# A change to a kernel

A Trainium2 kernel in raw Bass. Each change is traced through the code before it is run; then its result is given, and at the end why.

## The inputs

From the reference program:

~~~python
D_MODEL = 1024
BATCH = 1
SEQ = 512
DEPTH = 2
CONV_WIDTH = D_MODEL
CONV_K = 3
HEAD_DIM = 64
V_HEAD_DIM = 2 * HEAD_DIM
N_DIFF_HEADS = D_MODEL // V_HEAD_DIM
QK_WIDTH = N_DIFF_HEADS * 2 * HEAD_DIM
ATTN_WIDTH = N_DIFF_HEADS * V_HEAD_DIM
ROT_DIM = HEAD_DIM // 4
ROPE_THETA = 500000.0
Q_BLOCK = 128
D_FF = ((8 * D_MODEL // 3 + 255) // 256) * 256
NORM_EPS = 1e-6
N_BRANCHES = 2
IN_WIDTH = 3 * CONV_WIDTH + 2 * QK_WIDTH + ATTN_WIDTH + N_BRANCHES * D_MODEL
kernel_name = "hybrid_gated_conv_diffattn_macaron_encoder"
_drawn_inputs = setup_inputs
def setup_inputs(seed: int = 0) -> dict:
    key = jax.random.key(seed)
    ks = jax.random.split(key, 14)
    nrm = jax.random.normal
    D = D_MODEL
    return {
        "x": nrm(ks[0], (BATCH, SEQ, D), jnp.float32),
        "w_in": nrm(ks[1], (DEPTH, D, IN_WIDTH), jnp.float32) * D ** -0.5,
        "b_gate": nrm(ks[2], (DEPTH, N_BRANCHES * D), jnp.float32) * 0.01,
        "conv_w": nrm(ks[3], (DEPTH, CONV_K, CONV_WIDTH), jnp.float32) * CONV_K ** -0.5,
        "w_conv_out": nrm(ks[4], (DEPTH, CONV_WIDTH, D), jnp.float32) * CONV_WIDTH ** -0.5,
        "w_attn_out": nrm(ks[5], (DEPTH, ATTN_WIDTH, D), jnp.float32) * ATTN_WIDTH ** -0.5,
        "lam_vec": nrm(ks[6], (DEPTH, 4, HEAD_DIM), jnp.float32) * 0.1,
        "subln_w": 1.0 + 0.02 * nrm(ks[7], (DEPTH, V_HEAD_DIM), jnp.float32),
        "w_o": nrm(ks[8], (DEPTH, D, D), jnp.float32) * D ** -0.5,
        "ffn1_w13": nrm(ks[9], (DEPTH, D, 2 * D_FF), jnp.float32) * D ** -0.5,
        "ffn1_w2": nrm(ks[10], (DEPTH, D_FF, D), jnp.float32) * D_FF ** -0.5,
        "ffn2_w13": nrm(ks[11], (DEPTH, D, 2 * D_FF), jnp.float32) * D ** -0.5,
        "ffn2_w2": nrm(ks[12], (DEPTH, D_FF, D), jnp.float32) * D_FF ** -0.5,
        "norm_w": 1.0 + 0.02 * nrm(ks[13], (DEPTH, 6, D), jnp.float32),
    }
def setup_inputs(seed=0):
    import zlib
    import numpy as np
    out = dict(_drawn_inputs(seed))
    spreads = {}
    factors = {'b_gate': 8.0, 'subln_w': 3.994}
    for name, (base, spread) in spreads.items():
        noise = np.random.default_rng([zlib.crc32(name.encode()), seed]).standard_normal(out[name].shape)
        drawn = base * np.exp(spread * noise) if base else spread * noise
        out[name] = __import__('jax').numpy.asarray(drawn.astype(out[name].dtype))
    for name, factor in factors.items():
        out[name] = (out[name] * factor).astype(out[name].dtype)
    return out
~~~

## The kernel

This version passes the check below. Parts that the changes do not touch are left out, as marked.

~~~python
import math
import numpy as np
import concourse.bass as bass
from concourse import mybir
from contextlib import ExitStack
DEPTH = 2
D = 1024
T = 512
DFF = 2816
HEADS = 8
P = 128
KT = D // P
FT = DFF // P
UP = FT // 2
TT = T // P
# ... lines 16 to 18 left out
STAGE = 2048
FFN = 2 * UP + UP
PAIRS = HEADS // 2
ATT = 6
MIX = ATT * PAIRS + 4 * 4 + 4
STAGES = 2 * FFN + MIX
M0 = FFN
GC0 = M0 + ATT * PAIRS
CO0 = GC0 + 4
AO0 = CO0 + 4
GA0 = AO0 + 4
WO0 = GA0 + 4
F20 = M0 + MIX
# ... lines 32 to 37 stand in the diff
    f32, f32r, i32 = mybir.dt.float32, mybir.dt.float32r, mybir.dt.int32
    ALU, ACT, AX = mybir.AluOpType, mybir.ActivationFunctionType, mybir.AxisListType
    ds = bass.ds
    with ExitStack() as ctx:
        def sb(name, shape, dt=f32):
            return ctx.enter_context(nc.sbuf_tensor(name, shape, dt))
        def sem(name):
            return ctx.enter_context(nc.semaphore(name))
# ... lines 46 to 48 left out
        yw = sb("yw", [P, KT, T])
        hid = sb("hid", [P, FT, T])
        raw = sb("raw", [P, 2, STAGE])
        wh = sb("wh", [P, 2, STAGE], f32r)
        wl = sb("wl", [P, 2, STAGE], f32r)
# ... lines 54 to 59 left out
        vh = sb("vh", [P, TT, 2, P], f32r)
        vl = sb("vl", [P, TT, 2, P], f32r)
        cosT = sb("cosT", [P, T])
        sinT = sb("sinT", [P, T])
# ... lines 64 to 70 stand in the diff
        bg = sb("bg", [P, DEPTH, 2, KT])
        cw = sb("cw", [P, DEPTH, 3, KT])
        sub = sb("sub", [P, DEPTH])
        lamc = sb("lamc", [P, 2, DEPTH])
        nlam = sb("nlam", [P, DEPTH])
        lsum = sb("lsum", [P, 2 * DEPTH])
        lexp = sb("lexp", [P, 2 * DEPTH])
        rv = sb("rv", [P, TT])
        rt = sb("rt", [P, TT])
        ry = sb("ry", [P, TT])
# ... lines 81 to 84 left out
        rtall = sb("rtall", [P, TT])
        gz, th, uz = yw[:, 0:2, :], yw[:, 2:4, :], yw[:, 4:6, :]
        zq, zk, shuf = yw[:, 0:2, :], yw[:, 2:4, :], yw[:, 4:6, :]
        pm = yw[:, 6:8, :]
        convb = hid[:, 18:20, :]
        att = hid[:, 16:18, :]
        cu = hid[:, 20:22, :]
        gatez = hid[:, 16:18, :]
        gateth = hid[:, 18:20, :]
# ... lines 94 to 107 stand in the diff
        y_scaled, co_read, ao_read = sem("y_scaled"), sem("co_read"), sem("ao_read")
        z_ready, q_hi, qk_lo = sem("z_ready"), sem("q_hi"), sem("qk_lo")
        v_hi, v_lo = sem("v_hi"), sem("v_lo")
# ... lines 111 to 117 stand in the diff
        N_CONST = 10
# ... lines 119 to 126 stand in the diff
                    .then_inc(w_loaded[slot], 16)
            def wide_src(w, L, col):
                return w[L, :, ds(col, 256)].rearrange("(k p) c -> p k c", p=P)
            def deep_src(w, L, row):
                return w[L, ds(row, 2 * P), :].rearrange("(k p) c -> p k c", p=P)
            def ffn(L, s0, w13, w2):
                a = s0 % 2
                with sp.Fori(0, UP) as i:
                    load(L, s0 + i * 2, a, wide_src(w13, L, i * 256))
                    load(L, s0 + i * 2 + 1, 1 - a, wide_src(w13, L, i * 256 + DFF))
                s1 = s0 + 2 * UP
                with sp.Fori(0, UP // 2) as i:
# ... lines 139 to 141 left out
            def four(L, s0, src):
                for n in range(4):
                    load(L, s0 + n, (s0 + n) % 2, src(n))
            with sp.Fori(0, DEPTH) as L:
                ffn(L, 0, ffn1_w13, ffn1_w2)
                with sp.Fori(0, PAIRS) as i:
                    for n, first in enumerate((3 * D, 4 * D, 5 * D, 0, D, 2 * D)):
                        load(L, M0 + i * ATT + n, (M0 + n) % 2, wide_src(w_in, L, i * 256 + first))
                four(L, GC0, lambda n: wide_src(w_in, L, 6 * D + n * 256))
                four(L, CO0, lambda n: deep_src(w_conv_out, L, n * 2 * P))
                four(L, AO0, lambda n: deep_src(w_attn_out, L, n * 2 * P))
                four(L, GA0, lambda n: wide_src(w_in, L, 7 * D + n * 256))
# ... lines 154 to 160 stand in the diff
        def _(pool):
# ... lines 162 to 184 stand in the diff
                    act.wait_ge(w_used, L * STAGES + s - 1)
                for q, v in ready:
                    act.wait_ge(q, v)
# ... lines 188 to 210 stand in the diff
                a = s0 % 2
                G = (L * 2 + w) * UP
                pre(L, n)
                def step(i, s, last, first=False):
# ... lines 215 to 217 left out
                    if first:
# ... lines 219 to 222 left out
                step(0, s0, False, first=True)
                with act.Fori(1, UP - 1) as i:
                    step(i, s0 + i * 2, False)
                step(UP - 1, s0 + 2 * (UP - 1), True)
                s1 = s0 + 2 * UP
                with act.Fori(0, (UP - 3) // 2) as i:
# ... lines 229 to 239 stand in the diff
                split(L, 0, 0, first=True)
                split(L, 1, 1, first=True)
                ffn(L, 0, 0, 0)
                split(L, M0, 1)
                post(L, 0)
                split(L, M0 + 1, 0)
                pre(L, 1)
                def qk(A, hh):
                    act.wait_ge(z_ready, A * 2 + 2)
                    if hh:
                        act.wait_ge(s_ready, A * 8 + 4)
                    act.activation(qh[:, :], zq[:, hh, :], ACT.Copy)
                    act.activation(kh[0:HD, 0, :], zk[0:HD, hh, :], ACT.Copy)
                    act.activation(kh[HD:P, 1, :], zk[HD:P, hh, :], ACT.Copy).then_inc(q_hi, 1)
                def softmax(A, j):
                    act.wait_ge(s_max, A * 8 + j + 1)
                    for c in range(2):
                        act.activation(pm[:, c, :], PS[:, SC + c, :], ACT.Exp, bias=nmx[:, j % 2, c:c + 1], scale=SCALE,
                                       accum_out=psums[:, j % 2, c:c + 1]).then_inc(s_exp, 1)
                def a_evac(A, j):
                    act.wait_ge(a_tr, A * 8 + j + 1)
                    if j % 4 == 0:
                        act.wait_ge(pv, A * 2 + j // 4 + CREDIT)
                    act.activation(aT[:, 0, :, (j % 4) * P:(j % 4 + 1) * P],
                                   PS[:, TR, :].rearrange("p (k q) -> p k q", q=P), ACT.Copy).then_inc(a_hi, 1)
                def v_split(i, s):
                    act.wait_ge(w_used, L * STAGES + s + 1)
                    for t in range(TT):
                        ins = act.activation(vh[:, t, :, :], PS[:, t // 2, (t % 2) * 256:(t % 2 + 1) * 256]
                                             .rearrange("p (h d) -> p h d", d=P), ACT.Copy, scale=rtall[:, t:t + 1])
                    ins.then_inc(v_hi, 1)
                def o_evac(A, i, hh):
                    act.wait_ge(pv, A * 2 + hh + 1 + CREDIT)
                    act.activation(sq[:, 1, :], PS[:, OB, :], ACT.Square)
                    act.activation(hid[:, ds(i * 2 + 8 + hh, 1), :], PS[:, OB, :].unsqueeze(1), ACT.Copy).then_inc(o_sq, 1)
# ... lines 275 to 314 left out
                def gate(n, g, t, dst):
                    act.wait_ge(gate_z, L * 8 + 4 * g + t + 1)
                    for j in range(2):
                        ins = act.activation(dst[:, j, :], gatez[:, j, :], ACT.Tanh, scale=0.5,
                                             bias=bg[:, ds(L, 1), g, 2 * t + j])
                    ins.then_inc(gate_th, 1)
# ... lines 321 to 326 left out
                for t in range(4):
                    if t < 2:
                        split(L, CO0 + t + 2, (CO0 + t) % 2, hid[:, 2 * t + 4:2 * t + 6, :], [(conv_done, L * PAIRS + t + 3)])
                    else:
                        split(L, CO0 + t + 2, (CO0 + t) % 2, hid[:, 2 * t + 4:2 * t + 6, :], [(o_done, L * HEADS + 2 * t - 2 + CREDIT)])
                for t in range(2):
                    split(L, AO0 + t + 2, (AO0 + t) % 2, hid[:, 2 * t + 12:2 * t + 14, :], [(o_done, L * HEADS + 2 * t + 6 + CREDIT)])
                split(L, AO0 + 4, AO0 % 2)
                for m in range(KT):
                    act.wait_ge(y_ready, L * (5 * KT) + 2 * KT + m + 1)
                    act.activation(hid[:, 8 + m, :], PS[:, m, :], ACT.Copy, scale=0.5).then_inc(ao_read, 1)
# ... lines 338 to 344 left out
                for t in range(3):
                    if t < 2:
                        split(L, WO0 + t + 2, (WO0 + t) % 2, hid[:, 2 * t + 4:2 * t + 6, :], [(m_ready, L * 4 + t + 3)])
                    else:
                        split(L, F20, F20 % 2)
                post(L, 1)
                split(L, F20 + 1, (F20 + 1) % 2)
                ffn(L, 1, F20, 2)
# ... lines 353 to 361 stand in the diff
                pe.matmul(PS[:, bank, :], hi, xlo, start=False, stop=False)
                return pe.matmul(PS[:, bank, :], lo, xhi, start=False, stop=stop)
            def wide_ops(L, s, slot, ordinal, banks, norm=None):
                def step(k, j):
                    def run():
                        if k == 0 and j == 0:
                            pe.wait_ge(w_lo, L * STAGES + s + (RAW_CREDIT + 1))
                            pe.wait_ge(wide_read, L * WIDE + ordinal + (READ_CREDIT - 1))
                        if norm is not None and j == 0:
                            pe.wait_ge(xw_ready, L * (3 * KT) + norm * KT + k + 1)
                        mm = product(banks + j, slot, k * 256 + j * P, xh[:, k, :], xl[:, k, :], k == 0, k == KT - 1)
                        if k == KT - 1 and j == 1:
                            mm.then_inc(w_used, 1)
                    return run
                return [step(k, j) for k in range(KT) for j in range(2)]
            def wide_stage(*a, **kw):
# ... lines 378 to 395 stand in the diff
                    ops.pop(0)()
                    ops.pop(0)()
                for k in range(KT):
                    go(a)
# ... lines 400 to 407 left out
            def deep_stage(L, s, slot, first, last, bank_free=None, y=None):
                pe.wait_ge(w_lo, L * STAGES + s + (RAW_CREDIT + 1))
                for m in (list(range(KT)) if last or bank_free is None else [4, 5, 6, 7, 0, 1, 2, 3]):
                    if bank_free is not None:
                        bank_free(m)
                    for kk in range(2):
                        mm = product(m, slot, kk * D + m * P, jit[:, slot, 0, kk, :], jit[:, slot, 1, kk, :],
                                     first and kk == 0, last and kk == 1)
                    if last:
                        mm.then_inc(y_ready, 1)
                if last:
                    pe.drain()
                    pe.sem_inc(w_used, 1)
                else:
                    mm.then_inc(w_used, 1)
# ... lines 423 to 440 left out
            with pe.Fori(0, DEPTH) as L:
# ... lines 442 to 445 left out
                def v_ops(L, s, slot, ordinal):
                    def step(t, k0):
                        def run():
                            if t == 0 and k0 == 0:
                                pe.wait_ge(w_lo, L * STAGES + s + (RAW_CREDIT + 1))
                                pe.wait_ge(wide_read, L * WIDE + ordinal + (READ_CREDIT - 1))
                            o = PS[:, t // 2, (t % 2) * 256:(t % 2 + 1) * 256]
                            for k in (k0, k0 + 1):
# ... lines 454 to 456 left out
                                mm = pe.matmul(o, xl[:, k, t * P:(t + 1) * P], hi, start=False, stop=(k == KT - 1))
                            if t == TT - 1 and k0 == KT - 2:
                                mm.then_inc(w_used, 1)
                        return run
                    return [step(t, k0) for t in range(TT) for k0 in range(0, KT, 2)]
                def stage_ops(i, n):
                    s, slot, o = M0 + i * ATT + n, (M0 + n) % 2, o0 + i * ATT + n
# ... lines 464 to 467 left out
                def scores(A, j):
                    hh, qt = j // 4, j % 4
                    if qt == 0:
                        pe.wait_ge(qk_lo, A * 2 + hh + 1)
                    pe.wait_ge(s_exp, A * 16 + 2 * j + CREDIT)
                    q = slice(qt * P, (qt + 1) * P)
                    for c in range(2):
                        pe.matmul(PS[:, SC + c, :], qh[:, q], kh[:, c, :], start=True, stop=False)
                        pe.matmul(PS[:, SC + c, :], qh[:, q], kl[:, c, :], start=False, stop=False)
                        mm = pe.matmul(PS[:, SC + c, :], ql[:, q], kh[:, c, :], start=False, stop=True)
                    mm.then_inc(s_ready, 1)
                def a_transpose(A, j):
                    pe.wait_ge(a_ready, A * 8 + j + 1)
                    pe.wait_ge(a_lo, A * 8 + j + CREDIT)
                    for kt in range(TT):
                        mm = pe.transpose(PS[:, TR, kt * P:(kt + 1) * P], att[:, j % 2, kt * P:(kt + 1) * P], ident[:, :])
                    mm.then_inc(a_tr, 1)
                def values(A, hh):
                    pe.wait_ge(a_lo, A * 8 + 4 * hh + 4 + CREDIT)
                    pe.wait_ge(v_lo, A + 1)
                    pe.wait_ge(o_done, A * 2 + hh + CREDIT)
                    for kt in range(TT):
                        pe.matmul(PS[:, OB, :], vh[:, kt, hh, :], aT[:, 0, kt, :], start=(kt == 0), stop=False)
                        pe.matmul(PS[:, OB, :], vh[:, kt, hh, :], aT[:, 1, kt, :], start=False, stop=False)
                        mm = pe.matmul(PS[:, OB, :], vl[:, kt, hh, :], aT[:, 0, kt, :], start=False, stop=(kt == TT - 1))
                    mm.then_inc(pv, 1)
                def out_stat(A, hh):
                    pe.wait_ge(o_sq, A * 2 + hh + 1)
                    for t in range(TT):
# ... lines 497 to 504 stand in the diff
                    for j in range(8):
                        scores(A, j)
                        work(flow, 6)
                        if j == 5:
# ... lines 509 to 515 left out
                def tail(i, flow):
                    A = L * PAIRS + i
# ... lines 518 to 533 left out
                for t in range(4):
                    def gates_read(m):
                        if m == 0:
                            pe.wait_ge(wide_read, L * WIDE + o1 + 4 + READ_CREDIT)
                        if m == 4:
                            pe.wait_ge(o_done, L * HEADS + HEADS + CREDIT)
# ... lines 540 to 553 left out
                norm_wide(L, 3)
                ffn(L, F20, o1 + 8, 2)
        @block.vector
        def _(dve):
# ... lines 558 to 569 stand in the diff
            dve.tensor_tensor(sub[:, :], sub[:, :], lamc[:, 1, :], ALU.mult)
            lv = lamv.rearrange("p (l a b d) -> p (l a) b d", l=DEPTH, a=2, b=2)
            prod = hid[:, 1, 0:DEPTH * 2 * HD].rearrange("p (l d) -> p l d", d=HD)
            dve.tensor_tensor(prod, lv[:, :, 0, :], lv[:, :, 1, :], ALU.mult)
            dve.drain()
            dve.tensor_reduce(lsum[:, :], prod, AX.X, ALU.add).then_inc(lam_sum, 1)
            dve.wait_ge(lam_exp, 1)
            le = lexp[:, :].rearrange("p (l a) -> p l a", a=2)
            dve.tensor_tensor(nlam[:, :], le[:, :, 1], le[:, :, 0], ALU.subtract)
            dve.drain()
            dve.tensor_tensor(nlam[:, :], nlam[:, :], lamc[:, 0, :], ALU.subtract).then_inc(params, 1)
            dve.drain()
            def rsqrt(bank_cols, count, done):
                dve.tensor_scalar(rv[:, :], bank_cols, 1.0 / count, EPS, ALU.mult, ALU.add)
                dve.drain()
# ... lines 585 to 602 stand in the diff
                dve.tensor_tensor(wl[:, slot, :], raw[:, slot, :], wh[:, slot, :].bitcast(f32), ALU.subtract).then_inc(w_lo, 1)
            def x_lo(L, n, k):
# ... lines 605 to 628 stand in the diff
                dve.tensor_tensor(dst, PS[:, bank:bank + 2, :], rows(rpre[:, :]), ALU.mult).then_inc(done, 1)
            def used(L, s):
                dve.wait_ge(w_used, L * STAGES + s + 1)
# ... lines 632 to 639 stand in the diff
                    scaled(gz, 0, wide_read)
                    dve.drain()
                    dve.sem_inc(gz_ready, 1)
                    if not first:
# ... lines 644 to 648 left out
                    dve.scalar_tensor_tensor(out=gz, in0=th, scalar=1.0, in1=gz, op0=ALU.add, op1=ALU.mult)
                    dve.drain()
                    dve.scalar_tensor_tensor(out=hid[:, ds(i * 2, 2), :], in0=gz, scalar=0.5, in1=uz,
                                             op0=ALU.mult, op1=ALU.mult).then_inc(h_ready, 1)
                    dve.drain()
                step(0, s0, False, first=True)
                with dve.Fori(1, UP - 1) as i:
                    step(i, s0 + i * 2, False)
                step(UP - 1, s0 + 2 * (UP - 1), True)
                s1 = s0 + 2 * UP
                with dve.Fori(0, (UP - 3) // 2) as i:
                    split(L, s1 + i * 2 + 2, a, hid[:, ds(i * 4 + 4, 2), :])
# ... lines 661 to 676 stand in the diff
                    dve.tensor_tensor(shuf, shuf, rows(sinT[:, :]), ALU.mult)
                    dve.tensor_tensor(z, z, rows(cosT[:, :]), ALU.mult)
                    dve.drain()
                    dve.tensor_tensor(z, z, shuf, ALU.add).then_inc(z_ready, 1)
                    dve.drain()
                def qk(A, hh):
                    dve.wait_ge(q_hi, A * 2 + hh + 1)
                    dve.tensor_tensor(ql[:, :], zq[:, hh, :], qh[:, :].bitcast(f32), ALU.subtract)
                    dve.tensor_tensor(kl[0:HD, 0, :], zk[0:HD, hh, :], kh[0:HD, 0, :].bitcast(f32), ALU.subtract)
                    dve.tensor_tensor(kl[HD:P, 1, :], zk[HD:P, hh, :], kh[HD:P, 1, :].bitcast(f32), ALU.subtract) \
                       .then_inc(qk_lo, 1)
                def row_max(A, j):
                    dve.wait_ge(s_ready, A * 8 + j + 1)
                    dve.tensor_reduce(mx[:, :], PS[:, SC:SC + 2, :], AX.X, ALU.max)
                    dve.drain()
                    dve.tensor_scalar(nmx[:, j % 2, :], mx[:, :], -SCALE, None, ALU.mult).then_inc(s_max, 1)
                def combine(A, j):
                    dve.wait_ge(s_exp, A * 16 + 2 * j + 2 + CREDIT)
                    dve.reciprocal(rsum[:, :], psums[:, j % 2, :])
                    dve.drain()
                    if j >= 2:
                        dve.wait_ge(a_tr, A * 8 + j - 1)
                    dve.tensor_scalar(att[:, j % 2, :], pm[:, 1, :], rsum[:, 1:2], nlam[:, ds(L, 1)], ALU.mult, ALU.mult)
                    dve.drain()
                    dve.scalar_tensor_tensor(out=att[:, j % 2, :], in0=pm[:, 0, :], scalar=rsum[:, 0:1], in1=att[:, j % 2, :],
                                             op0=ALU.mult, op1=ALU.add).then_inc(a_ready, 1)
                def a_evac(A, j):
                    dve.wait_ge(a_hi, A * 8 + j + 1)
                    sl = slice((j % 4) * P, (j % 4 + 1) * P)
                    dve.tensor_tensor(aT[:, 1, :, sl], PS[:, TR, :].rearrange("p (k q) -> p k q", q=P),
                                      aT[:, 0, :, sl].bitcast(f32), ALU.subtract).then_inc(a_lo, 1)
                def v_split(A):
                    dve.wait_ge(v_hi, A + 1)
                    for t in range(TT):
                        ins = dve.scalar_tensor_tensor(
                            out=vl[:, t, :, :], in0=PS[:, t // 2, (t % 2) * 256:(t % 2 + 1) * 256].rearrange("p (h d) -> p h d", d=P),
                            scalar=rtall[:, t:t + 1], in1=vh[:, t, :, :].bitcast(f32), op0=ALU.mult, op1=ALU.subtract)
# ... lines 714 to 720 stand in the diff
                    dve.scalar_tensor_tensor(out=o, in0=o, scalar=sub[:, ds(L, 1)], in1=PS[:, OB, :].unsqueeze(1),
                                             op0=ALU.mult, op1=ALU.mult).then_inc(o_done, 1)
                def conv(i):
                    yc2 = hid[:, ds(i * 2, 2), :]
                    dve.tensor_tensor(cu, cu, yc2, ALU.mult)
                    dve.drain()
                    for n in (1, 0, 2):
                        for hh in range(2):
                            w3 = cw[:, ds(L, 1), n, ds(i * 2 + hh, 1)]
                            u = cu[:, hh:hh + 1, :]
                            yc = hid[:, ds(i * 2 + hh, 1), :]
                            if n == 1:
                                dve.tensor_scalar(yc, u, w3, None, ALU.mult)
                                continue
                            to, of = (slice(1, T), slice(0, T - 1)) if n == 0 else (slice(0, T - 1), slice(1, T))
                            dve.scalar_tensor_tensor(out=yc[:, :, to], in0=u[:, :, of], scalar=w3, in1=yc[:, :, to],
                                                     op0=ALU.mult, op1=ALU.add)
                        dve.drain()
                    dve.tensor_tensor(yc2, yc2, convb, ALU.mult).then_inc(conv_done, 1)
                    dve.drain()
                def qkv(i, first=False):
# ... lines 742 to 758 stand in the diff
                    combine(A, 0)
                    row_max(A, 1)
                    combine(A, 1)
# ... lines 762 to 767 left out
                    qk(A, 1)
                    used(L, s)
                    scaled(convb, 2, wide_read)
# ... lines 771 to 777 stand in the diff
                    row_max(A, 6)
                    a_evac(A, 4)
                    combine(A, 6)
                    used(L, s + 1)
                    scaled(hid[:, ds(i * 2, 2), :], 0, wide_read)
                    out_norm(A, 0)
                    row_max(A, 7)
# ... lines 785 to 801 stand in the diff
                    attend(i)
                    qkv(i + 1)
                attend(PAIRS - 1)
                for t in range(4):
                    used(L, GC0 + t)
                    dve.wait_ge(gate_th, L * 8 + t + CREDIT)
                    scaled(gatez, 2 * (t % 2), wide_read)
# ... lines 809 to 815 stand in the diff
                    split(L, CO0 + t + 2, (CO0 + t) % 2, hid[:, 2 * t + 4:2 * t + 6, :])
                dve.wait_ge(gate_th, L * 8 + 4 + CREDIT)
                for m in range(KT):
                    dve.wait_ge(y_ready, L * (5 * KT) + KT + m + 1)
                    dve.scalar_tensor_tensor(out=hid[:, m, :], in0=yw[:, m, :], scalar=1.0, in1=PS[:, m, :],
                                             op0=ALU.add, op1=ALU.mult).then_inc(co_read, 1)
# ... lines 822 to 828 left out
                for t in range(4):
                    used(L, GA0 + t)
                    scaled(gatez, 2 * (t % 2), wide_read)
                    dve.drain()
                    dve.sem_inc(gate_z, 1)
# ... lines 834 to 837 left out
                    dve.wait_ge(gate_th, L * 8 + 5 + t + CREDIT)
                    dve.scalar_tensor_tensor(out=gateth, in0=gateth, scalar=1.0, in1=hid[:, 8 + 2 * t:10 + 2 * t, :],
                                             op0=ALU.add, op1=ALU.mult)
                    dve.drain()
                    dve.scalar_tensor_tensor(out=hid[:, 2 * t:2 * t + 2, :], in0=hid[:, 2 * t:2 * t + 2, :], scalar=0.5,
                                             in1=gateth, op0=ALU.mult, op1=ALU.add).then_inc(m_ready, 1)
                    dve.drain()
                for t in range(3):
                    if t < 2:
# ... lines 847 to 855 stand in the diff
    inv = (np.float32(500000.0) ** (-np.arange(0, rot, 2, dtype=np.float32) / np.float32(rot))).astype(np.float32)
    ang = np.arange(T, dtype=np.float32)[None, :] * inv[:, None]
    cos, sin = np.cos(ang).astype(np.float32), np.sin(ang).astype(np.float32)
    C, S = np.ones((P, T), np.float32), np.zeros((P, T), np.float32)
# ... lines 860 to 863 left out
def kernel(**inputs):
# ... lines 865 to 868 left out
    init = [0.8 - 0.6 * math.exp(-0.3 * l) for l in range(DEPTH)]
    lam_const = np.broadcast_to(np.array(init + [1.0 - v for v in init], np.float32), (P, 2 * DEPTH))
    def columns(v):
        return v.reshape(-1, P).T
    arrays = {
        "xT": a["x"][0].T, "w_in": a["w_in"], "w_conv_out": a["w_conv_out"], "w_attn_out": a["w_attn_out"],
        "w_o": a["w_o"], "ffn1_w13": a["ffn1_w13"], "ffn1_w2": a["ffn1_w2"], "ffn2_w13": a["ffn2_w13"],
        "ffn2_w2": a["ffn2_w2"], "norm_wT": columns(a["norm_w"]), "b_gateT": columns(a["b_gate"]),
        "conv_wT": columns(a["conv_w"]), "sublnT": columns(a["subln_w"]), "lam_vec": a["lam_vec"],
# ... lines 878 to 886 left out
~~~

## The check

Each version is built for the chip and then run in the instruction-level simulator with its race detector on. The run must end, and the outputs must be finite and agree with the reference within bounds. A version can fail by a data race, a semaphore race, a deadlock, NaN or inf, wrong values, a read of memory that it has not written, or a refusal by the build. The simulator fills memory that was never written with NaN and refuses most reads of bytes that still belong to an earlier tile.

## Change 1, to the kernel above

~~~diff
--- before.py
+++ after.py
@@ -32,6 +32,7 @@
 WIDE = 2 * 2 * UP + ATT * PAIRS + 8
 RAW_CREDIT = 2
 READ_CREDIT = 2
+POOL_SUMS = 5
 CREDIT = 1
 def encoder_kernel(nc, xT, w_in, w_conv_out, w_attn_out, w_o, ffn1_w13, ffn1_w2, ffn2_w13, ffn2_w2,
                    norm_wT, b_gateT, conv_wT, sublnT, lam_vec, ropeC, ropeS, ident_in, lam_const, out):
@@ -64,7 +65,6 @@
         rpre = sb("rpre", [P, T])
         acc = sb("acc", [P, T])
         sq = sb("sq", [P, 2, T])
-        diag = sq[:, 0, :].rearrange("p (t c) -> p t c", c=P)
         ones = sb("ones", [P, P])
         ident = sb("ident", [P, P])
         nw = sb("nw", [P, DEPTH, 6, KT])
@@ -94,14 +94,17 @@
         lamv = hid[:, 0, 0:DEPTH * 4 * HD]
         PS = ctx.enter_context(nc.psum_tensor("PS", [P, 8, T], f32))
         SC, TR, OB = 4, 6, 7
-        consts_in, x_in, y_out = sem("consts_in"), sem("x_in"), sem("y_out")
+        small_in, tables_in, y_out = sem("small_in"), sem("tables_in"), sem("y_out")
+        x_in = [sem(f"x_in{k}") for k in range(KT)]
         cleared, params = sem("cleared"), sem("params")
         lam_sum, lam_exp = sem("lam_sum"), sem("lam_exp")
         w_loaded = [sem("w_loaded0"), sem("w_loaded1")]
         w_hi, w_lo, w_used = sem("w_hi"), sem("w_lo"), sem("w_used")
-        x_ready, x_hi, xw_ready = sem("x_ready"), sem("x_hi"), sem("xw_ready")
-        sq_ready, acc_done = sem("sq_ready"), sem("acc_done")
-        stat, diag_ready, wide, r_ready = sem("stat"), sem("diag_ready"), sem("wide"), sem("r_ready")
+        u_ready = sem("u_ready")
+        x_new = [sem("x_even"), sem("x_odd")]
+        x_hi, xw_ready = sem("x_hi"), sem("xw_ready")
+        sq_ready, acc_done, acc_ready = sem("sq_ready"), sem("acc_done"), sem("acc_ready")
+        stat, rt_ready, wide, r_ready = sem("stat"), sem("rt_ready"), sem("wide"), sem("r_ready")
         wide_read = sem("wide_read")
         gz_ready, th_ready, h_ready = sem("gz_ready"), sem("th_ready"), sem("h_ready")
         y_ready = sem("y_ready")
@@ -111,7 +114,7 @@
         s_ready, s_max, s_exp = sem("s_ready"), sem("s_max"), sem("s_exp")
         a_ready = sem("a_ready")
         a_tr, a_hi, a_lo = sem("a_tr"), sem("a_hi"), sem("a_lo")
-        pv, o_sq, o_stat, o_diag, o_wide, o_done = (sem("pv"), sem("o_sq"), sem("o_stat"), sem("o_diag"),
+        pv, o_sq, o_stat, o_rt, o_wide, o_done = (sem("pv"), sem("o_sq"), sem("o_stat"), sem("o_rt"),
                                                     sem("o_wide"), sem("o_done"))
         conv_done = sem("conv_done")
         gate_z, gate_th, m_ready = sem("gate_z"), sem("gate_th"), sem("m_ready")
@@ -119,8 +122,6 @@
         block = ctx.enter_context(nc.Block())
         @block.sync
         def _(sp):
-            for k in range(KT):
-                sp.dma_start(x[:, k, :], xT[k * P:(k + 1) * P, :]).then_inc(x_in, 16)
             def load(L, s, slot, src):
                 sp.wait_ge(w_lo, L * STAGES + s + (RAW_CREDIT - 1))
                 sp.dma_start(raw[:, slot, :].rearrange("p (k c) -> p k c", c=src.shape[-1]), src) \
@@ -154,7 +155,7 @@
                 four(L, WO0, lambda n: deep_src(w_o, L, n * 2 * P))
                 ffn(L, F20, ffn2_w13, ffn2_w2)
             for k in range(KT):
-                sp.wait_ge(x_ready, DEPTH * 3 * KT - KT + k + 1 + CREDIT)
+                sp.wait_ge(x_new[k % 2], DEPTH * (3 * KT // 2) + k // 2 + 1)
                 sp.dma_start(out[k * P:(k + 1) * P, :], x[:, k, :]).then_inc(y_out, 16)
             sp.wait_ge(y_out, 16 * KT)
         @block.gpsimd
@@ -162,23 +163,56 @@
             pool.memset(ones[:, :], 1.0).then_inc(cleared, 1)
             for t in (kh, kl):
                 pool.memset(t[:, :, :].bitcast(f32), 0.0).then_inc(cleared, 1)
-            def sums(L, n):
-                for k in range(1, KT - 1):
-                    pool.wait_ge(sq_ready, L * (6 * KT) + n * KT + k + 1)
-                    if k > 1:
-                        pool.wait_ge(acc_done, L * 36 + n * 6 + k - 1)
-                    pool.tensor_tensor(acc[:, :], acc[:, :], sq[:, k % 2, :], ALU.add).then_inc(acc_done, 1)
+            def split(L, s, slot, after=False):
+                if after:
+                    pool.wait_ge(w_lo, L * STAGES + s + RAW_CREDIT)
+                pool.wait_ge(w_hi, L * STAGES + s + 1)
+                pool.tensor_tensor(wl[:, slot, :], raw[:, slot, :], wh[:, slot, :].bitcast(f32), ALU.subtract) \
+                    .then_inc(w_lo, 1)
+            def update(L, n, k):
+                pool.wait_ge(u_ready, L * (3 * KT) + n * KT + k + 1)
+                pool.wait_ge(x_in[k], 16)
+                pool.tensor_tensor(x[:, k, :], x[:, k, :], yw[:, k, :], ALU.add).then_inc(x_new[1], 1)
+            def add(L, n, k, src):
+                pool.wait_ge(sq_ready, L * (6 * KT) + n * KT + k + 1)
+                if k > 1:
+                    pool.wait_ge(acc_done, L * (6 * POOL_SUMS) + n * POOL_SUMS + k - 1)
+                pool.tensor_tensor(acc[:, :], acc[:, :], src, ALU.add).then_inc(acc_done, 1)
+            def pre(L, n):
+                for step in (1, 3, -1, 5, -2, -3, 7, -4, -5):
+                    if step > 0:
+                        update(L, n, step)
+                    else:
+                        add(L, 2 * n, -step, yw[:, -step, :])
+            def post(L, n):
+                for k in range(1, POOL_SUMS + 1):
+                    add(L, 2 * n + 1, k, sq[:, k % 2, :])
             with pool.Fori(0, DEPTH) as L:
-                with pool.Fori(0, 6) as n:
-                    sums(L, n)
+                split(L, 0, 0, after=True)
+                pre(L, 0)
+                post(L, 0)
+                split(L, M0 + 1, (M0 + 1) % 2, after=True)
+                pre(L, 1)
+                with pool.Fori(0, ATT * PAIRS // 2) as i:
+                    split(L, M0 + 2 + i * 2, M0 % 2)
+                    split(L, M0 + 3 + i * 2, (M0 + 1) % 2)
+                post(L, 1)
+                split(L, F20 + 1, (F20 + 1) % 2, after=True)
+                pre(L, 2)
+                post(L, 2)
+            for k in (3, 7):
+                update(DEPTH, 0, k)
         @block.scalar
         def _(act):
-            for dst, src in ((nw, norm_wT), (bg, b_gateT), (cw, conv_wT), (sub, sublnT), (lamc, lam_const),
-                             (cosT, ropeC), (sinT, ropeS), (ident, ident_in)):
+            for dst, src in ((nw, norm_wT), (bg, b_gateT), (cw, conv_wT), (sub, sublnT), (lamc, lam_const)):
                 flat = dst[:, :] if len(dst.shape) == 2 else dst[:].rearrange(
                     "p a b -> p (a b)" if len(dst.shape) == 3 else "p a b c -> p (a b c)")
-                act.dma_start(flat, src[:, :]).then_inc(consts_in, 16)
-            act.dma_start(lamv, lam_vec.rearrange("l a d -> (l a d)").partition_broadcast(P)).then_inc(consts_in, 16)
+                act.dma_start(flat, src[:, :]).then_inc(small_in, 16)
+            act.dma_start(lamv, lam_vec.rearrange("l a d -> (l a d)").partition_broadcast(P)).then_inc(small_in, 16)
+            for k in range(KT):
+                act.dma_start(x[:, k, :], xT[k * P:(k + 1) * P, :]).then_inc(x_in[k], 16)
+            for dst, src in ((ident, ident_in), (cosT, ropeC), (sinT, ropeS)):
+                act.dma_start(dst[:, :], src[:, :]).then_inc(tables_in, 16)
             def split(L, s, slot, src=None, ready=(), first=False):
                 act.wait_ge(w_loaded[slot], L * (8 * STAGES) + s * 8 + (16 - 8 * slot))
                 if not first:
@@ -188,23 +222,23 @@
                 if src is not None:
                     act.activation(jit[:, slot, 0, :, :], src, ACT.Copy)
                 act.activation(wh[:, slot, :], raw[:, slot, :], ACT.Copy).then_inc(w_hi, 1)
-            def square(L, n, k, src):
-                if k >= 3:
-                    act.wait_ge(acc_done, L * 36 + n * 6 + k - 2)
-                act.activation(acc[:, :] if k == 0 else sq[:, k % 2, :], src, ACT.Square).then_inc(sq_ready, 1)
+            def square(k, src, dst):
+                act.activation(acc[:, :] if k == 0 else dst, src, ACT.Square).then_inc(sq_ready, 1)
             def pre(L, n):
                 for k in range(KT):
-                    act.wait_ge(x_ready, L * (3 * KT) + ((n - 1) * KT + k + 1 if n else 0) + CREDIT)
+                    act.wait_ge(x_new[k % 2], L * (3 * KT // 2) + n * KT // 2 + k // 2 + 1)
                     act.activation(xh[:, k, :], x[:, k, :], ACT.Copy, scale=nw[:, ds(L, 1), 2 * n, k]).then_inc(x_hi, 1)
-                    square(L, 2 * n, k, x[:, k, :])
+                    square(k, x[:, k, :], yw[:, k, :])
             def rms(L, n):
-                act.wait_ge(wide, L * 6 + 2 * n + 1)
+                act.wait_ge(wide, L * 6 + 2 * n + 1 + CREDIT)
                 act.activation(rpre[:, :], PS[:, 5, :], ACT.Copy).then_inc(r_ready, 1)
             def post(L, n):
                 y0 = (0, 3 * KT, 4 * KT)[n]
                 for m in range(KT):
                     act.wait_ge(y_ready, L * (5 * KT) + y0 + m + 1)
-                    square(L, 2 * n + 1, m, PS[:, m, :])
+                    if m >= 3:
+                        act.wait_ge(acc_done, L * (6 * POOL_SUMS) + (2 * n + 1) * POOL_SUMS + m - 2)
+                    square(m, PS[:, m, :], sq[:, m % 2, :])
                     act.activation(yw[:, m, :], PS[:, m, :], ACT.Copy, scale=nw[:, ds(L, 1), 2 * n + 1, m]) \
                        .then_inc(y_scaled, 1)
             def ffn(L, w, s0, n):
@@ -229,11 +263,10 @@
                     split(L, s1 + i * 2 + 2, a, hid[:, ds(i * 4 + 4, 2), :], [(h_ready, G + i * 2 + 3)])
                     split(L, s1 + i * 2 + 3, 1 - a, hid[:, ds(i * 4 + 6, 2), :], [(h_ready, G + i * 2 + 4)])
                 split(L, s1 + UP - 1, a, hid[:, FT - 2:FT, :], [(h_ready, G + UP)])
-            for credited in (s_exp, gate_th):
+            for credited in (s_exp, gate_th, y_scaled):
                 act.sem_inc(credited, CREDIT)
             act.wait_ge(lam_sum, 1)
             act.activation(lexp[:, :], lsum[:, :], ACT.Exp).then_inc(lam_exp, 1)
-            act.wait_ge(x_in, 16 * KT)
             act.wait_ge(params, 1)
             act.wait_ge(cleared, 3)
             with act.Fori(0, DEPTH) as L:
@@ -353,9 +386,9 @@
                 post(L, 2)
         @block.tensor
         def _(pe):
-            pe.wait_ge(consts_in, 16 * 9)
+            for credited in (pv, wide):
+                pe.sem_inc(credited, CREDIT)
             pe.wait_ge(cleared, 3)
-            pe.sem_inc(pv, CREDIT)
             def product(bank, slot, off, xhi, xlo, start, stop):
                 hi, lo = wh[:, slot, off:off + P], wl[:, slot, off:off + P]
                 pe.matmul(PS[:, bank, :], hi, xhi, start=start, stop=False)
@@ -378,18 +411,19 @@
                 for op in wide_ops(*a, **kw):
                     op()
             def norm_stat(L, n):
-                pe.wait_ge(acc_done, L * 36 + n * 6 + 6)
+                pe.wait_ge(acc_ready, L * 6 + n + 1)
                 for t in range(TT):
-                    pe.matmul(PS[:, 4, t:t + 1], acc[:, t * P:(t + 1) * P], ones[:, 0:1], start=(t == 0), stop=False,
-                              skip_group_check=True)
-                pe.wait_ge(sq_ready, L * (6 * KT) + n * KT + KT)
+                    mm = pe.matmul(PS[:, 4, t:t + 1], acc[:, t * P:(t + 1) * P], ones[:, 0:1], start=True, stop=True)
+                mm.then_inc(stat, 1)
+            def spread(bank, done):
                 for t in range(TT):
-                    mm = pe.matmul(PS[:, 4, t:t + 1], sq[:, 1, t * P:(t + 1) * P], ones[:, 0:1], start=False,
-                                   stop=(t == TT - 1), skip_group_check=True)
-                mm.then_inc(stat, 1)
+                    mm = pe.matmul(PS[:, bank, t * P:(t + 1) * P], ry[:, t:t + 1].to_broadcast([P, P]), ident[:, :],
+                                   start=True, stop=True)
+                mm.then_inc(done, 1)
             def norm_wide(L, n):
-                pe.wait_ge(diag_ready, L * 6 + n + 1)
-                pe.matmul(PS[:, 5, :], ones[:, :], diag[:, :, :], start=True, stop=True).then_inc(wide, 1)
+                pe.wait_ge(rt_ready, L * 6 + n + 1)
+                pe.wait_ge(tables_in, 16 * 3)
+                spread(5, wide)
             def first_pair(L, s, ordinal, n):
                 a, b = (wide_ops(L, s + q, (s + q) % 2, ordinal + q, 2 * q, norm=n) for q in range(2))
                 def go(ops):
@@ -497,8 +531,8 @@
                         mm = pe.matmul(PS[:, OB, t:t + 1], sq[:, 1, t * P:(t + 1) * P], ones[:, 0:1], start=True, stop=True)
                     mm.then_inc(o_stat, 1)
                 def out_wide(A, hh):
-                    pe.wait_ge(o_diag, A * 2 + hh + 1)
-                    pe.matmul(PS[:, OB, :], ones[:, :], diag[:, :, :], start=True, stop=True).then_inc(o_wide, 1)
+                    pe.wait_ge(o_rt, A * 2 + hh + 1)
+                    spread(OB, o_wide)
                 def attend(i):
                     A = L * PAIRS + i
                     flow = stage_ops(i, 3) + stage_ops(i, 4) + stage_ops(i, 5)
@@ -558,12 +592,14 @@
             for _ in range(RAW_CREDIT):
                 dve.memset(rv[:, :], 0.0).then_inc(w_lo, 1)
                 dve.drain()
-            for credited in (a_lo, o_done, x_ready):
+            for credited in (a_lo, o_done):
                 dve.sem_inc(credited, CREDIT)
             for _ in range(READ_CREDIT):
                 dve.drain()
                 dve.memset(rv[:, :], 0.0).then_inc(wide_read, 1)
-            dve.wait_ge(consts_in, 16 * 9)
+            dve.memset(yw[:, :, :], 0.0)
+            dve.memset(PS[:, 5, :], 0.0)
+            dve.wait_ge(small_in, 16 * 6)
             for n in (1, 5):
                 dve.tensor_scalar(nw[:, :, n, :], nw[:, :, n, :], 0.5, None, ALU.mult)
             dve.tensor_scalar(bg[:, :, :, :], bg[:, :, :, :], 0.5, None, ALU.mult)
@@ -585,18 +621,19 @@
                 dve.tensor_scalar(rt[:, :].bitcast(i32), rv[:, :].bitcast(i32), 1, None, ALU.logical_shift_right)
                 dve.drain()
                 dve.tensor_scalar(ry[:, :].bitcast(i32), rt[:, :].bitcast(i32), -1.0, float(0x5F3759DF), ALU.mult, ALU.add)
-                for _ in range(3):
+                for step in range(3):
                     dve.drain()
                     dve.tensor_tensor(rt[:, :], ry[:, :], ry[:, :], ALU.mult)
                     dve.drain()
                     dve.scalar_tensor_tensor(out=rt[:, :], in0=rt[:, :], scalar=-0.5, in1=rv[:, :], op0=ALU.mult, op1=ALU.mult)
                     dve.drain()
-                    dve.scalar_tensor_tensor(out=ry[:, :], in0=rt[:, :], scalar=1.5, in1=ry[:, :], op0=ALU.add, op1=ALU.mult)
+                    ins = dve.scalar_tensor_tensor(out=ry[:, :], in0=rt[:, :], scalar=1.5, in1=ry[:, :], op0=ALU.add,
+                                                   op1=ALU.mult)
+                ins.then_inc(done, 1)
                 dve.drain()
-                dve.tensor_tensor(diag[:, :, :], ident[:, :].unsqueeze(1).to_broadcast([P, TT, P]),
-                                  ry[:, :].unsqueeze(2).to_broadcast([P, TT, P]), ALU.mult).then_inc(done, 1)
-                dve.drain()
-            def split(L, s, slot, src=None):
+            def split(L, s, slot, src=None, after=False):
+                if after:
+                    dve.wait_ge(w_lo, L * STAGES + s + RAW_CREDIT)
                 dve.wait_ge(w_hi, L * STAGES + s + 1)
                 if src is not None:
                     dve.tensor_tensor(jit[:, slot, 1, :, :], src, jit[:, slot, 0, :, :].bitcast(f32), ALU.subtract)
@@ -605,24 +642,40 @@
                 dve.wait_ge(x_hi, L * (3 * KT) + n * KT + k + 1)
                 dve.scalar_tensor_tensor(out=xl[:, k, :], in0=x[:, k, :], scalar=nw[:, ds(L, 1), 2 * n, k],
                                          in1=xh[:, k, :].bitcast(f32), op0=ALU.mult, op1=ALU.subtract).then_inc(xw_ready, 1)
-            def pre_rms(L, n):
-                dve.wait_ge(stat, L * 6 + 2 * n + 1)
-                rsqrt(PS[:, 4, 0:TT], D, diag_ready)
-            def post(L, n, s=None):
-                dve.wait_ge(stat, L * 6 + 2 * n + 2)
-                rsqrt(PS[:, 4, 0:TT], D, diag_ready)
-                dve.wait_ge(wide, L * 6 + 2 * n + 2)
-                dve.wait_ge(y_scaled, L * (3 * KT) + n * KT + KT)
+            def norm(L, n, squares):
+                dve.wait_ge(acc_done, L * (6 * POOL_SUMS) + (n + 1) * POOL_SUMS)
+                for q in range(2):
+                    dve.wait_ge(sq_ready, L * (6 * KT) + n * KT + KT - 1 + q)
+                    ins = dve.tensor_tensor(acc[:, :], acc[:, :], squares[q], ALU.add)
+                    if q == 0:
+                        dve.drain()
+                ins.then_inc(acc_ready, 1)
+                dve.wait_ge(stat, L * 6 + n + 1)
+                rsqrt(PS[:, 4, 0:TT], D, rt_ready)
+            def pre_norm(L, n):
+                norm(L, 2 * n, (yw[:, KT - 2, :], yw[:, KT - 1, :]))
+            def post_norm(L, n):
+                norm(L, 2 * n + 1, (sq[:, 0, :], sq[:, 1, :]))
+            def due(L, n, k):
+                if k == 0:
+                    dve.wait_ge(wide, L * 6 + 2 * n + CREDIT)
+                    dve.wait_ge(y_scaled, L * (3 * KT) + n * KT + CREDIT)
+                dve.tensor_tensor(yw[:, k, :], PS[:, 5, :], yw[:, k, :], ALU.mult).then_inc(u_ready, 1)
+            def add(k):
+                dve.wait_ge(x_in[k], 16)
+                dve.tensor_tensor(x[:, k, :], x[:, k, :], yw[:, k, :], ALU.add).then_inc(x_new[k % 2], 1)
+            def update(L, n, s=None):
                 for k in range(KT):
-                    dve.tensor_tensor(yw[:, k, :], PS[:, 5, :], yw[:, k, :], ALU.mult)
-                    dve.drain()
-                    dve.tensor_tensor(x[:, k, :], x[:, k, :], yw[:, k, :], ALU.add).then_inc(x_ready, 1)
-                    if k == 1 and s is not None:
-                        split(L, s, s % 2)
-                    if k and n < 2:
-                        x_lo(L, n + 1, k - 1)
-                if n < 2:
-                    x_lo(L, n + 1, KT - 1)
+                    due(L, n, k)
+                    if k % 2 == 0:
+                        dve.drain()
+                        add(k)
+                    else:
+                        if k == 1 and s is not None:
+                            split(L, s, s % 2, after=True)
+                    if k:
+                        x_lo(L, n, k - 1)
+                x_lo(L, n, KT - 1)
             def rows(t):
                 return t.unsqueeze(1).to_broadcast([P, 2, T])
             def scaled(dst, bank, done):
@@ -632,8 +685,8 @@
             def ffn(L, w, s0, n):
                 a = s0 % 2
                 G = (L * 2 + w) * UP
-                pre_rms(L, n)
-                split(L, s0 + 2, a)
+                pre_norm(L, n)
+                split(L, s0 + 2, a, after=True)
                 def step(i, s, last, first=False):
                     used(L, s)
                     dve.wait_ge(r_ready, L * 3 + n + 1)
@@ -661,16 +714,13 @@
                     split(L, s1 + i * 2 + 3, 1 - a, hid[:, ds(i * 4 + 6, 2), :])
                 split(L, s1 + UP - 1, a, hid[:, FT - 2:FT, :])
             with dve.Fori(0, DEPTH) as L:
-                split(L, 0, 0)
-                split(L, 1, 1)
-                for k in range(KT):
-                    x_lo(L, 0, k)
+                update(L, 0, 1)
                 ffn(L, 0, 0, 0)
                 split(L, M0, 1)
-                post(L, 0, M0 + 1)
-                def rope(z, bank, after):
+                post_norm(L, 0)
+                update(L, 1)
+                def rope(z, bank):
                     scaled(z, bank, wide_read)
-                    after()
                     dve.drain()
                     dve.stream_shuffle(shuf, z, list(range(8, 16)) + list(range(8)) + list(range(16, 32)))
                     dve.drain()
@@ -714,7 +764,7 @@
                     ins.then_inc(v_lo, 1)
                 def out_norm(A, hh):
                     dve.wait_ge(o_stat, A * 2 + hh + 1)
-                    rsqrt(PS[:, OB, 0:TT], P, o_diag)
+                    rsqrt(PS[:, OB, 0:TT], P, o_rt)
                 def out_scale(A, i, hh):
                     dve.wait_ge(o_wide, A * 2 + hh + 1)
                     o = hid[:, ds(i * 2 + 8 + hh, 1), :]
@@ -742,17 +792,15 @@
                     A, s = L * PAIRS + i, M0 + i * ATT
                     used(L, s)
                     if first:
-                        split(L, s + 2, M0 % 2)
                         dve.wait_ge(r_ready, L * 3 + 2)
-                    rope(zq, 0, lambda: None if first else split(L, s + 2, M0 % 2))
+                    rope(zq, 0)
                     used(L, s + 1)
-                    rope(zk, 2, lambda: split(L, s + 3, (M0 + 1) % 2))
+                    rope(zk, 2)
                     qk(A, 0)
                     used(L, s + 2)
                     v_split(A)
                     dve.drain()
                     dve.sem_inc(wide_read, 1)
-                    split(L, s + 4, M0 % 2)
                 def attend(i):
                     A, s = L * PAIRS + i, M0 + i * ATT + 3
                     row_max(A, 0)
@@ -771,7 +819,6 @@
                     row_max(A, 4)
                     a_evac(A, 2)
                     combine(A, 4)
-                    split(L, s + 2, (M0 + 3) % 2)
                     row_max(A, 5)
                     a_evac(A, 3)
                     combine(A, 5)
@@ -785,17 +832,15 @@
                     a_evac(A, 5)
                     combine(A, 7)
                     out_scale(A, i, 0)
-                    split(L, s + 3, M0 % 2)
                     a_evac(A, 6)
                     used(L, s + 2)
                     scaled(cu, 2, wide_read)
-                    split(L, s + 4, (M0 + 1) % 2)
                     a_evac(A, 7)
                     dve.drain()
                     conv(i)
                     out_norm(A, 1)
                     out_scale(A, i, 1)
-                pre_rms(L, 1)
+                pre_norm(L, 1)
                 dve.tensor_copy(rtall[:, :], ry[:, :])
                 qkv(0, first=True)
                 with dve.Fori(0, PAIRS - 1) as i:
@@ -809,7 +854,7 @@
                     dve.drain()
                     dve.sem_inc(gate_z, 1)
                     if t < 2:
-                        split(L, GC0 + t + 2, (GC0 + t) % 2)
+                        split(L, GC0 + t + 2, (GC0 + t) % 2, after=(t == 0))
                     else:
                         split(L, GC0 + t + 2, (GC0 + t) % 2, hid[:, 2 * t - 4:2 * t - 2, :])
                 for t in range(3):
@@ -847,9 +892,15 @@
                         split(L, WO0 + t + 2, (WO0 + t) % 2, hid[:, 2 * t + 4:2 * t + 6, :])
                     else:
                         split(L, F20, F20 % 2)
-                post(L, 1, F20 + 1)
+                post_norm(L, 1)
+                update(L, 2)
                 ffn(L, 1, F20, 2)
-                post(L, 2)
+                post_norm(L, 2)
+            for k in (0, 1, 3, 2, 5, 4, 7, 6):
+                due(DEPTH, 0, k)
+                if k not in (3, 7):
+                    dve.drain()
+                    add(k)
 def rope_tables():
     rot = HD // 4
     half = rot // 2
~~~

### Trace

1. Hunks in order.
- Constants: `POOL_SUMS = 5`; `diag` goes.
- Semaphores: `small_in`, `tables_in`, `x_in[k]`, `u_ready`, `x_new[0/1]`, `acc_ready`, `rt_ready` and `o_rt` come. `x_ready` and `diag_ready` go.
- SP: x loads move to the Act queue; output stores wait on `x_new[k % 2]`.
- Pool: takes weight splits (`wl`, `w_lo`), odd x updates, and five adds per norm into `acc`.
- Act: DMAs regrouped; pre squares go to `yw`; `y_scaled` is credited.
- PE: `wide` is credited; `norm_stat` is a single pass; `spread` replaces the diag product (banks 5 and OB).
- DVE: memsets of `yw` and bank 5; `rsqrt` signals on `ry`; `norm`, `due`, `add`, `update`; attention splits are removed; a final loop applies the last update.

2. Is `w_lo` still a clean count with two incrementing engines? Two credits come first.
- Pool split 0 waits 2. DVE split 1 (`after=True`) waits 3, so it follows Pool's. DVE split 2 waits 4. DVE continues through M0.
- Pool split M0+1 waits M0+3, so M0 is done.
- The Pool loop covers M0+2+2i and M0+3+2i for i = 0..11, ending at M0+25 = GC0+1.
- DVE's GC0+2 waits GC0+4, which needs all of those. DVE goes on to F20. Pool's F20+1 waits F20+3, and DVE's F20+2 waits F20+4.
- Layer 1 split 0 waits STAGES+2.

Each handover is ordered and no stage is skipped or doubled.

3. Is `wl[slot]` free when Pool writes it? Pool waits `w_hi` ≥ s+1. Act raised that after `w_used` ≥ s-1, so stage s-2 was consumed. The `first=True` splits of layer 1 follow Act's `post(L, 2)`, which waited on the last `y_ready`. Pool's stages are all wide, so no `jit` half is dropped.

4. First update. `yw` and bank 5 are zeroed by DVE, with many drains before `due`. `wide` ≥ 1 and `y_scaled` ≥ 1 are met by the credits, and `add` waits `x_in[k]`, so x becomes x + 0. For n=1, `wide` ≥ 3 means norms 0 and 1 plus the credit, and `y_scaled` ≥ 9 means eight copies. For L=1, n=0 they are 7 and 25. `rms` gained the same credit. The counts agree.

5. Can the update interleaving deadlock? DVE: due 0, add 0, due 1, split 1, `x_lo` 0, due 2, add 2, `x_lo` 1. `x_lo` 1 needs `x_hi` 2, hence Pool's update 1, which waits `u_ready` 2 and `x_in[1]`. Pool's update 3 waits 4, reached by due 3 after `x_lo` 1. Update 5 precedes Pool's adds 2 and 3, and needs due 5, which follows `x_lo` 3, fed by update 3. Update 7 needs due 7 after `x_lo` 5, fed by update 5. Act's `pre` waits on no `acc_done`. The cycle never closes on itself.

6. Inside the layers, `x_new[0]` is raised only by DVE and `x_new[1]` only by Pool, in the order 1, 3, 5, 7. Act's wait for k=5 in layer 0, n=1 is 4+2+1 = 7, which is Pool's seventh increment. Act then overwrites `yw[:, k, :]`, whose reader, the add into x, has finished.

7. `acc` chain: k=1 waits `sq_ready` 2, so `acc` holds square 0. k=5 waits `acc_done` base+4. DVE waits base+5, then adds squares 6 and 7 with a drain between. In `post`, Act m=3 overwrites `sq[:, 1, :]` after base+1, and m=7 after base+5. PE reads `acc` only after `acc_ready`; Act's next square 0 follows PE's later `y_ready`, or an x update gated by `wide`. In `pre`, DVE reuses `yw` only after all five Pool adds.

8. `norm_stat` opens four separate columns with `start=True`. The Trainium skill's PSUM page says that clearing touches bits and not data, so finished single-matmul columns survive. Bank 4's y was copied by Act before `sq_ready` of m=7.

9. `spread`: lhsT[k, m] = ry[k, t] and rhs = ident, so out[m, n] = ry[n, t], the value the diag product gave. Both operands are SBUF fp32; whether a zero-step stationary operand is refused, the Trainium skill does not say. Is `ry` rewritten too early? Each later `rsqrt` follows a wait on `wide`, `r_ready` or `o_wide`, so PE has read it.

10. Constants. Six small DMAs give 96, the waited value. `cosT` and `sinT` have no direct DVE wait, but `r_ready` follows `wide`, which follows PE's `tables_in` ≥ 48. Act reads `nw` after `params`.

11. Removed DVE splits carried `w_hi` waits. Did `zq`/`zk` reuse rely on them? DVE's own `qk` waits `q_hi` after Act's reads. `convb` and `cu` are not written by Act in the printed lines. `nmx` reuse is covered by `s_exp`. Some attend lines are left out.

12. Final loop: order (0, 1, 3, 2, 5, 4, 7, 6), adding on DVE for all but 3 and 7. After the layers `x_new[1]` is 6 × 4 = 24 and `u_ready` is 48. `due` raises `u_ready`: k=0 to 49, k=1 to 50, k=3 to 51, k=2 to 52. Pool's `update(DEPTH, 0, 3)` waits 52, and for 7 it waits 56, the last one. Both `due` results exist by then, so the values are sound.

13. Who raises `x_new[1]` here? DVE `add(1)` and `add(5)`, and Pool 3 and 7. SP waits 24+1 = 25 for k=1, 26 for k=3, 27 for k=5 and 28 for k=7.
- For 25: Pool 3 starts after `u_ready` 52, raised by an instruction behind `add(1)` on DVE's FIFO queue. Only `add(1)` can be first.
- For 26: after `due(2)` DVE runs drain, `add(2)`, `due(5)`, drain, `add(5)`. None of these waits on Pool; `add(5)` waits only `x_in[5]`. Pool's update 3 waits only `u_ready` and `x_in[3]`. The second increment can therefore come from either engine.

If DVE's comes first, SP passes `sp.wait_ge(x_new[k % 2], DEPTH * (3 * KT // 2) + k // 2 + 1)` at 26 and stores x[3] while Pool may still be writing it.

14. Could timing close this? Pool has one add to do against three DVE instructions, so Pool 3 will usually land first. But the architecture page of the Trainium skill has engines synchronising through semaphores only, and DVE and Pool can block each other on the shared port. Speed is not an order. The 27 wait needs 1, 3 and 5, since Pool 7 follows Pool 3; 28 needs all four.

15. Weighing: the handovers on `w_lo`, the credits, the `acc` chain and the update interleaving hold. The one open place is the tail, where two engines raise `x_new[1]` unordered and the wait for 26 can be met by either. The same spot implies a data race on x[3], but the ambiguous wait comes first. The forecast is a semaphore race on `x_new[1]`.

Verdict before the run: it fails with a semaphore race (chance of passing: 14 in 100).

### Result

The version failed with a semaphore race.

~~~text
SemaphoreRace: DVE (I-7788) increments semaphore 122:x_odd from 26 to 27 and is not ordered after SP (I-475)'s wait for it >= 26, which can be met by Pool (I-805) (incremented it to 26) and also by this update: on hardware the wait may pass after either.
~~~

## Trying a fix

Step 13 of the trace found this fault. The message's Pool I-805 is `update(DEPTH, 0, 3)`, raising `x_odd` to 26; DVE I-7788 is `add(5)`, raising it to 27; SP I-475 waits for 26 before storing `x[:, 3, :]`. A repair must put `add(5)` behind Pool's increment.

~~~diff
--- before.py
+++ after.py
@@ -900,4 +900,6 @@
                 due(DEPTH, 0, k)
                 if k not in (3, 7):
+                    if k == 5:
+                        dve.wait_ge(x_new[1], DEPTH * (3 * KT // 2) + 2)
                     dve.drain()
                     add(k)
~~~

With the wait for 26, `add(5)` follows `add(1)` and Pool's update 3, the two increments that SP's wait counts. Pool's update 7 needs `u_ready` 56 from `due(6)`, behind `add(5)`, so 27 and 28 are ordered too. No cycle arises: update 3 needs only `u_ready` 52, which `due(2)` supplies before the new wait. The remaining risk is a second fault hidden near the end of the run, such as the ordering of the other stores. Chance of passing: 88 in 100.

The patched version passed the check.

The run confirms that ordering `add(5)` behind Pool's update 3 is enough for this check; the patched version was not run on a chip. The patch cures the fault. It gives up the overlap of `add(5)` and the `due` calls after it with Pool's update 3. "A repair must put `add(5)` behind Pool's increment" is too narrow: leaving all four odd adds of the tail to Pool would also give the semaphore one raiser.

## Why change 1 failed

The rule is that an increment which a counting wait did not count, and which could meet the wait in place of one that it did count, is safe only if it is ordered after that wait or after the increments that the wait counted. The message applies it, and `add(5)` had neither order. Before the change SP waited on `x_ready`, which DVE alone raised after its credit, in the order of the stores.

A chip could be harmed: engines meet only through semaphores, so if DVE came first, SP could store x[3] before Pool's add landed (not run).

The trace in hindsight. The forecast before the first run was right, and step 13 decided it. In step 14, "since Pool 7 follows Pool 3" covers only half of its claim: Pool 7 also waits for `u_ready` 56, raised by `due` for k=6, which stands behind `add(5)`. Step 11 rested partly on left-out lines. Step 9 left open whether the zero-step stationary operand is accepted; the patched version passes with `spread` unchanged, which settles it for the build and simulator. The race on x[3] that step 15 names is gone as well, since SP's 26 now means `add(1)` and Pool's update 3.

To carry over. When a tail or epilogue splits work between two engines differently from the main loop, list for each counting wait which engines can make each value. Then check each increment that the wait does not count: if it is ordered neither after the wait nor after the increments that the wait counts, and can stand in for one of them, the wait does not name its data. A wait for the full sum of both engines' increments leaves none uncounted, so it holds whichever engine comes last.
